# A change to a kernel

A Trainium2 kernel in raw Bass. Each change is traced through the code before it is run; then its result is given, and at the end why.

## The inputs

From the reference program:

~~~python
D_MODEL = 1024
BATCH = 1
SEQ = 512
DEPTH = 1
MEM_LEN = 256
EPS = 1e-6
SSD_HEADS = 16
SSD_HEAD_DIM = 64
SSD_WIDTH = SSD_HEADS * SSD_HEAD_DIM
SSD_GROUPS = 4
SSD_STATE = 128
CONV_WIDTH = 4
SSD_CHUNK = 128
CONV_CH = SSD_WIDTH + 2 * SSD_GROUPS * SSD_STATE
DA_HEADS = 8
DA_HEAD_DIM = 64
DA_V_DIM = 2 * DA_HEAD_DIM
DA_WIDTH = DA_HEADS * DA_V_DIM
Q_BLOCK = 128
NUM_BUCKETS = 32
MAX_DISTANCE = 128
IN_SIZES = (SSD_WIDTH, CONV_CH, SSD_HEADS, DA_WIDTH, DA_WIDTH, DA_WIDTH)
IN_WIDTH = SSD_WIDTH + CONV_CH + SSD_HEADS + 3 * DA_WIDTH
MIX_WIDTH = SSD_WIDTH + DA_WIDTH
CROSS_HEADS = 4
CROSS_HEAD_DIM = D_MODEL // CROSS_HEADS
D_FF = 2816
N_ATTN_HEADS = 8
HEAD_DIM = 64
ATTN_WIDTH = N_ATTN_HEADS * HEAD_DIM
CONV_GROUPS = 8
CONV_WIDTH_2 = 512
CONV_K = 3
D_FF_2 = 4 * D_MODEL
PLE_DIM = 256
SPLIT_SIZES = (ATTN_WIDTH, ATTN_WIDTH, ATTN_WIDTH, CONV_WIDTH_2, CONV_WIDTH_2, CONV_WIDTH_2, D_MODEL, D_MODEL)
D_IN = sum(SPLIT_SIZES)
_drawn_inputs = setup_inputs
def setup_inputs(seed=0):
    out = dict(first_inputs(seed))
    for name, value in second_inputs(seed + 1).items():
        if name != "x":
            out[name + "_2"] = value
    return out
def setup_inputs(seed=0):
    import zlib
    import numpy as np
    out = dict(_drawn_inputs(seed))
    spreads = {}
    factors = {'norm_ffn1_w': 3.701,
     'conv_b': 5.553,
     'd_skip': 5.176,
     'ssd_norm_w': 3.892,
     'subln_w': 4.89,
     'norm_cross_w': 8.0,
     'norm_mem_w': 8.0,
     'norm_ffn2_w': 6.735,
     'g_ple_2': 23.659}
    for name, (base, spread) in spreads.items():
        noise = np.random.default_rng([zlib.crc32(name.encode()), seed]).standard_normal(out[name].shape)
        drawn = base * np.exp(spread * noise) if base else spread * noise
        out[name] = __import__('jax').numpy.asarray(drawn.astype(out[name].dtype))
    for name, factor in factors.items():
        out[name] = (out[name] * factor).astype(out[name].dtype)
    return out
~~~

## The kernel

This version passes the check below. Parts that the changes do not touch are left out, as marked.

~~~python
from contextlib import ExitStack
import numpy as np
import concourse.bass as bass
from concourse import mybir
F32 = mybir.dt.float32
F32R = mybir.dt.float32r
ALU = mybir.AluOpType
ACT = mybir.ActivationFunctionType
AX_X = mybir.AxisListType.X
ds = bass.ds
P = 128
S = 512
TT = S // P
D = 1024
# ... lines 15 to 24 left out
NEG = -3.0e38
MASK = 1.0e30
SH, SHD, SG, SN = 16, 64, 4, 128
GH = SH // SG
# ... lines 29 to 76 left out
def build(nc, wstream, xT, memT, pT, cols_d, rows_d, wdt_d, relb_d, consts_d, onehot_d, pen_d, out):
    ctx = ExitStack()
    with ctx:
        sems = {}
        def sem(name):
            if name not in sems:
                sems[name] = ctx.enter_context(nc.semaphore(name))
            return sems[name]
# ... lines 85 to 102 left out
        def tok(a):
# ... lines 104 to 126 left out
        square = fixed("square", [S])
        rfin_row = fixed("rfin_row", [S])
# ... lines 129 to 137 left out
        rstd_col = fixed("rstd_col", [TT])
# ... lines 139 to 145 left out
        def at(name, kb, shape, dt=F32):
            off = REGION + int(kb * 1024)
            size = int(np.prod(shape)) * 4
            assert off + size <= REGION_END, (name, off + size - REGION_END)
            return nc.alloc_sbuf_tensor_at(name, [P] + shape, dt, offset=off)
        ident, tri_le, ones, flip, neg_ge, neg_ones, tri_lt = (consts[:, i * P:(i + 1) * P] for i in range(7))
# ... lines 152 to 168 left out
        sumsq2 = at("sumsq2", 88, [S])
        square2 = at("square2", 90, [S])
        z_tok = at("z_tok", 0, [TT, D])
        bc = at("bc", 16, [8, S])
        xs_tok = at("xs_tok", 32, [TT, D])
        xs_T = at("xs_T", 48, [8, S])
        conv_in = at("conv_in", 92.5, [S + 3])
        conv_acc = at("conv_acc", 88.5, [S])
        dt_pre = at("dt_pre", 70.5, [TT, SH])
        dt_T = at("dt_T", 64, [S])
        dt_exp = at("dt_exp", 70.75, [TT, SH])
        dt_ln = at("dt_ln", 71, [TT, SH])
        dt = at("dt", 71.25, [TT, SH])
        a_row = at("a_row", 71.5, [SH])
        la = at("la", 71.75, [TT, SH])
        cum = at("cum", 72, [TT, SH])
        ecum = at("ecum", 72.5, [TT, SH])
        to_end = at("to_end", 72.75, [TT, SH])
        e_end = at("e_end", 73, [TT, SH])
        c_dec = at("c_dec", 73.25, [TT, SH])
        cb_m = at("cb_m", 74.5, [2, P])
        b_tok = at("b_tok", 75.5, [2, P])
# ... lines 191 to 196 stand in the diff
        y_a = at("y_a", 92.5, [GH, SHD])
        y_b = at("y_b", 93.5, [GH, SHD])
        y_c = at("y_c", 94.5, [GH, SHD])
        ysq_tmp = at("ysq_tmp", 69, [GH * SHD])
        ys_hi = at("ys_hi", 16, [DC, S], F32R)
        ys_lo = at("ys_lo", 32, [DC, S], F32R)
        q_T = at("q_T", 48, [AH, S])
        k_T = at("k_T", 64, [AH, S])
        v_tok = at("v_tok", 80, [TT, D])
        NB = P * (1 + 2 + 3 + 4)
        def in_gx(name, kb, shape):
            assert kb * 1024 + int(np.prod(shape)) * 4 <= 2 * DC * S * 4
            return nc.alloc_sbuf_tensor_at(name, [P] + shape, F32, offset=GX_HI + int(kb * 1024))
        prob = in_gx("prob", 4, [2, 2, NB])
        w_T = in_gx("w_T", 24, [NB])
        o_sq = in_gx("o_sq", 29, [S])
        lam_tmp = in_gx("lam_tmp", 29, [SHD])
        rsum = in_gx("rsum", 31, [2, 8])
        rrec = in_gx("rrec", 31.125, [2, 8])
        amin = in_gx("amin", 31.25, [2, 8])
        o_root = in_gx("o_root", 31.5, [TT * AH])
        o_rstd = in_gx("o_rstd", 31.625, [TT * AH])
# ... lines 219 to 226 left out
        bias_h = [square, rfin_row]
# ... lines 228 to 257 left out
        cacc = square
# ... lines 259 to 266 left out
        br_b = at("br_b", 90, [S])
        br_m = at("br_m", 92, [S])
        y_o2 = at("y_o2", 0, [DC, S])
        post_sq = at("post_sq", 56, [DC, S])
        early_sq = at("early_sq", 2, [4, HT])
        def post_square(name, idx):
            a, m = divmod(idx, DC)
            return early_sq[:, idx, :] if name == "pmlp" and idx < 4 else post_sq[:, m, tok(a)]
        post_sum = rfin_row
        up_hi = at("up_hi", 16, [HC, S], F32R)
        up_lo = at("up_lo", 48, [HC, S], F32R)
        f_acc = at("f_acc", 80, [DC, S])
        up_t = at("up_t", 0, [S])
        up_a = at("up_a", 2, [S])
        p_T = at("p_T", 4, [2, S])
        p_hi = at("p_hi", 8, [2, S], F32R)
        p_lo = at("p_lo", 12, [2, S], F32R)
        ple_t = at("ple_t", 16, [2, S])
        ple_g = at("ple_g", 20, [2, S])
        PLE_BANK = {0: 2, 1: 3, 2: 4, 3: 5, 4: 3, 5: 4, 6: 5, 7: 0}
        PROJ_BANK = {0: 0, 1: 1, 2: 6, 3: 2, 4: 1, 5: 6, 6: 2, 7: 3}
        PLE_UNIT = {m: UNIT0["ple2a"] + n for m, n in enumerate((0, 1, 2, 3, 6, 7, 9, 10))}
        PROJ_UNIT = {j: UNIT0["ple2a"] + n for j, n in enumerate((4, 5, 8, 11))}
# ... lines 290 to 295 stand in the diff
        unit_lo = sem("unit_lo")
        unit_done = sem("unit_done")
        tile_free = sem("tile_free")
        def wait(eng, s, value):
            if not isinstance(value, int) or value > 0:
                eng.wait_ge(s, value)
        def blocks(eng, n, body, peel=0):
            for i in range(peel):
                body(i)
            if n - peel == 1:
                body(n - 1)
            elif n > peel:
                with eng.Fori(peel, n) as i:
                    body(i)
        SIDE = 28
        KP = KH // 2
        def side_tiles(p, slot):
            n = 2 + 6 * p + 2 * slot
            return tuple(i for i in (n, n + 1) if i < SIDE)
        SIDE_BANK = [1, 0] + [0, 1, 0, 1, 0, 1] + [0, 1, 1, 0, 1, 0] * 3 + [0, 1]
        def side_before(n):
            same = [i for i in range(n) if SIDE_BANK[i] == SIDE_BANK[n]]
            return same[-1] + 1 if same else 0
# ... lines 319 to 333 left out
        def _(pool):
            def split_unit(r, s, parts=4):
                pool.wait_ge(unit_hi, r * RING + (s + 1))
                for q in range(parts):
                    part = slice(q * UNIT // 4, (q + 1) * UNIT // 4)
                    ins = nc.gpsimd.tensor_tensor(w_lo[:, s, part], w_raw[:, s, part], w_hi[:, s, part].bitcast(F32),
                                                  ALU.subtract)
                ins.then_inc(unit_lo, 1)
# ... lines 342 to 345 left out
            def post_sums(name, a, e):
                for idx in range(a, e):
                    h = tok(idx // DC)
# ... lines 349 to 378 left out
        def _(pe):
# ... lines 380 to 385 left out
            def tiles(stage, rhs, chunks, body, peel=0, ready=None, n=S, hooks=(), banks=2, together=1, count=0):
# ... lines 387 to 389 left out
                def block_of(i):
# ... lines 391 to 405 left out
                    for j in range(start, body):
                        T = TILE0[stage] + i * body + j
                        wait(pe, tile_free, T - banks + 1)
# ... lines 409 to 422 left out
            def split_tail(stage, rhs, chunks, hooks):
# ... lines 424 to 426 left out
                for a in range(2):
                    for j in range(count):
# ... lines 429 to 435 left out
                        for k in range(chunks):
# ... lines 437 to 439 left out
                            mm = products(U % RING, k % UC, bank[n % 2][:, 0:HT], [r[:, tok(a)] for r in rhs(k)],
# ... lines 441 to 447 left out
            def group_by_halves(stage, name, hooks):
                at_block = dict(hooks)
                def part(a, k, j):
                    if a == 0 and k == 0:
                        pe.wait_ge(unit_lo, UNIT0[stage] + j + 1)
                    mm = products((UNIT0[stage] + j) % RING, k, bank[2 + j][:, tok(a)],
                                  [r[:, tok(a)] for r in gx(k)], k == 0, k == DC - 1)
# ... lines 455 to 487 left out
            def half_norm(name, summed, a):
                def stat():
                    pe.wait_ge(sem("summed"), sum_count(summed, SQUARES[summed] + 1 - (0 if a else SPLIT["o2" if summed == "o2" else "down_b"][1])))
                    for t in range(2):
                        mm = nc.tensor.matmul(bank[7 - a][:, t:t + 1], sumsq[:, (2 * a + t) * P:(2 * a + t + 1) * P],
                                              ones[:, 0:1], start=True, stop=True)
                    mm.then_inc(norm_sem("stat"), 1)
                def row():
                    pe.wait_ge(norm_sem("col"), norm_count("col", f"{name}{a}", 1))
                    for t in range(2):
                        mm = nc.tensor.matmul(bank[7 - a][:, t * P:(t + 1) * P],
                                              rstd_col[:, 2 * a + t:2 * a + t + 1].to_broadcast([P, P]), ident,
# ... lines 500 to 502 left out
            def token_group(stage, g, lhs, n_tiles, group, order_of=(2, 3, 4, 5), between=None):
                for u in range(4):
                    U = UNIT0[stage] + 4 * g + u
                    pe.wait_ge(unit_lo, U + 1)
                    for t in range(n_tiles):
                        if u == 0 and group:
                            pe.wait_ge(sem("token_free"), group - n_tiles + t + 1)
# ... lines 510 to 520 left out
                    if between:
                        between(4 * g + u)
            def norm_hooks(name, summed, stats=1, together=1):
                def stat():
# ... lines 525 to 532 left out
                    for s in range(stats):
                        src = sumsq2 if s else post_sum if summed in POSTS else sumsq
                        for t in range(TT):
                            mm = nc.tensor.matmul(bank[7][:, s * TT + t:s * TT + t + 1], src[:, t * P:(t + 1) * P],
                                                  ones[:, 0:1], start=True, stop=True)
                    mm.then_inc(norm_sem("stat"), 1)
                def row():
                    pe.wait_ge(norm_sem("col"), norm_count("col", name, 1))
                    for t in range(TT):
                        mm = nc.tensor.matmul(bank[7][:, t * P:(t + 1) * P],
                                              rstd_col[:, t:t + 1].to_broadcast([P, P]), ident, start=True, stop=True)
                    mm.then_inc(norm_sem("row"), 1)
                    if stats == 2:
                        pe.wait_ge(norm_sem("ready"), norm_count("ready", name, 1))
                        for t in range(TT):
                            mm = nc.tensor.matmul(bank[7][:, t * P:(t + 1) * P],
                                                  root_col[:, TT + t:TT + t + 1].to_broadcast([P, P]), ident,
# ... lines 550 to 565 left out
            mm.then_inc(sem("brow_sum"), 1)
            ffn("ffn1", "n_ffn1", "load")
            tiles("xbc", gx, DC, 4, peel=1, ready=gx_ready("ffn1_out"), hooks=norm_hooks("n_mix", "ffn1_out"))
            pe.wait_ge(sem("wdt_lo"), 1)
            for k in range(DC):
                nc.tensor.matmul(bank[6][0:SH, :], wdt_hi[:, k, :], gx_hi[:, k, :], start=(k == 0), stop=False)
                nc.tensor.matmul(bank[6][0:SH, :], wdt_hi[:, k, :], gx_lo[:, k, :], start=False, stop=False)
                mm = nc.tensor.matmul(bank[6][0:SH, :], wdt_lo[:, k, :], gx_hi[:, k, :], start=False,
                                      stop=(k == DC - 1))
            mm.then_inc(sem("dt_mm"), 1)
            def turn_x(j):
                pe.wait_ge(sem("xbc_silu"), j + 1)
                wait(pe, sem("xs_copied"), j - 1)
                for t in range(TT):
                    mm = nc.tensor.transpose(bank[j % 2][:, t * P:(t + 1) * P],
                                             xs_T[:, j, t * P:(t + 1) * P], ident)
                mm.then_inc(sem("xs_turned"), 1)
            def between_z(u):
                if u == 0:
                    pe.wait_ge(tile_free, TILE0["q"])
                    pe.wait_ge(sem("dt_copied"), 1)
                    for t in range(TT):
                        mm = nc.tensor.transpose(bank[6][:, t * SH:(t + 1) * SH], dt_T[0:SH, t * P:(t + 1) * P],
# ... lines 589 to 616 stand in the diff
                if t > 0:
                    wait(pe, sem("cell_done"), n - SG + 1)
                    mm = nc.tensor.matmul(bank[4 + b][:, 2 * P:4 * P], bc[:, SG + g, t * P:(t + 1) * P],
                                          state[:, g, :, :], start=True, stop=True)
                mm = nc.tensor.matmul(bank[6 + b][:, 0:2 * P], b_tok[:, b, :], xdte[:, b, :, :],
                                      start=True, stop=True)
                mm.then_inc(sem("cell_y"), 1)
            def q_half(n):
                c, half = n // 2, n % 2
                if half == 0:
                    pe.wait_ge(unit_lo, UNIT0["q"] + c + 1)
                    pe.wait_ge(tile_free, TILE0["q"] + c)
                for k in range(4 * half, 4 * half + 4):
                    mm = products((UNIT0["q"] + c) % RING, k, bank[0][:, :], gx(k), k == 0, k == DC - 1)
                if half == 1:
                    mm.then_inc(unit_done, 1)
# ... lines 633 to 639 stand in the diff
                    q_half(n)
                if n > 0:
                    ssd_back(n - 1)
            def turn_y(j):
                if j == 0:
                    pe.wait_ge(sem("y_norm"), TT * SG)
                wait(pe, sem("ys_lo"), j - 1)
                for t in range(TT):
                    mm = nc.tensor.transpose(bank[6 + j % 2][:, t * P:(t + 1) * P],
                                             z_tok[:, t, j * P:(j + 1) * P], ident)
                mm.then_inc(sem("ys_turned"), 1)
            pe.wait_ge(tile_free, TILE0["k"])
            tiles("k", gx, DC, 4)
            for g in range(2):
                token_group("v", g, (gx_hi, gx_lo), TT, 8 + 4 * g, between=turn_y)
            pe.wait_ge(sem("token_free"), 16)
            pe.wait_ge(tile_free, TILE0["mix_ssd"])
            def ssd_part(h, ks):
                if ks[0] == 0:
                    pe.wait_ge(unit_lo, UNIT0["mix_ssd"] + h + 1)
                    pe.wait_ge(tile_free, TILE0["mix_ssd"] + h)
                for k in ks:
                    mm = products((UNIT0["mix_ssd"] + h) % RING, k, bank[1][:, :], (ys_hi[:, k, :], ys_lo[:, k, :]),
# ... lines 663 to 665 left out
            def score(h, i, c):
                n = h * 8 + i * 2 + c
                wait(pe, sem("score_read"), n - 2)
# ... lines 669 to 671 left out
            def turn(h):
# ... lines 673 to 676 left out
                for j in range(TT):
                    for i in range(j, TT):
                        base = 2 * P * (j == 3)
                        mm = nc.tensor.transpose(
                            bank[5 + min(j, 2)][:, base + (i - j) * P:base + (i - j + 1) * P],
                            prob[:, h % 2, 0, P * (i * (i + 1) // 2 + j):P * (i * (i + 1) // 2 + j + 1)], ident)
                mm.then_inc(sem("turned"), 1)
            def values(h):
                pe.wait_ge(sem("wT_dve"), 2 * (h + 1))
                pe.wait_ge(sem("wT_act"), h + 1)
                wait(pe, sem("o_nrmd"), h if h < AH - 1 else h - 1)
                wait(pe, sem("o_copied"), h)
# ... lines 689 to 696 left out
            def head_stat(h):
# ... lines 698 to 702 left out
                for t in range(TT):
                    mm = nc.tensor.matmul(bank[STAT_BANK[h]][:, STAT_AT + t:STAT_AT + t + 1],
                                          o_sq[:, t * P:(t + 1) * P], ones[:, 0:1], start=True, stop=True)
                mm.then_inc(sem("o_stat"), 1)
            def head_row(h):
                pe.wait_ge(sem("o_col"), h + 1)
                for t in range(TT):
                    mm = nc.tensor.matmul(bank[ROW_BANK[h]][:, t * P:(t + 1) * P],
                                          o_rstd[:, h * TT + t:h * TT + t + 1].to_broadcast([P, P]), ident,
# ... lines 712 to 760 left out
            def m_stat():
                pe.wait_ge(sem("m_sum"), DC + 1)
                for t in range(MT):
                    mm = nc.tensor.matmul(bank[6][:, t:t + 1], m_sum[:, t * P:(t + 1) * P], ones[:, 0:1],
                                          start=True, stop=True)
                mm.then_inc(sem("m_stat"), 1)
            def m_rows():
                pe.wait_ge(sem("m_col"), 1)
                for t in range(MT):
                    mm = nc.tensor.matmul(bank[6][:, t * P:(t + 1) * P], m_rstd[:, t:t + 1].to_broadcast([P, P]),
                                          ident, start=True, stop=True)
# ... lines 772 to 795 left out
            pe.wait_ge(sem("token_free"), 20)
# ... lines 797 to 803 left out
            def x_score(n):
                hd, i = n // TT, n % TT
                wait(pe, sem("x_exp"), n - 1)
# ... lines 807 to 812 left out
            def x_turn(n):
                hd, i = n // TT, n % TT
                pe.wait_ge(sem("x_prob"), n + 1)
                if i == 0:
                    wait(pe, sem("x_pT"), 2 * hd)
                for kk in range(MT):
                    mm = nc.tensor.transpose(bank[5 + kk][:, i * P:(i + 1) * P],
                                             px[:, n % 4, kk * P:(kk + 1) * P], ident)
                mm.then_inc(sem("x_turned"), 1)
            def x_values(hd):
                pe.wait_ge(sem("x_pT"), 2 * (hd + 1))
                for e in range(2):
                    wait(pe, sem("ox_lo"), 2 * hd + e - 1)
# ... lines 826 to 858 left out
            def stick_z(p):
                wait(pe, sem("w_exp"), 2 * p)
# ... lines 861 to 884 left out
            def stick_values(h):
                pe.wait_ge(sem("w_masked"), h + 1)
                if h % 2 == 0:
                    pe.wait_ge(tile_free, TILE0["conv2"] + side_tiles(h // 2 + 1, 0)[0] + 1)
                    wait(pe, sem("o2_lo"), h // 2)
# ... lines 890 to 897 left out
            pe.wait_ge(sem("token_free"), 24)
# ... lines 899 to 984 left out
        def _(act):
            chain = [0]
            def link(ins):
                chain[0] += 1
                ins.then_inc(sem("act_chain"), 1)
                act.wait_ge(sem("act_chain"), chain[0])
            def round_unit(v, j):
# ... lines 992 to 998 left out
                wait(act, unit_done, v - RING + 1)
                nc.scalar.copy(w_hi[:, j, :], w_raw[:, j, :]).then_inc(unit_hi, 1)
# ... lines 1001 to 1006 left out
            def norm(name, stats=1, width=D):
                act.wait_ge(norm_sem("stat"), norm_count("stat", name, 1))
                if stats == 1:
                    ins = nc.scalar.activation(root_col[:, 0:TT], bank[7][:, 0:TT], ACT.Sqrt, bias=eps_col[:, :],
                                               scale=1.0 / width)
                else:
                    ins = nc.scalar.activation(root_col[:, :], bank[7][:, 0:2 * TT], ACT.Copy, scale=1.0 / width)
                ins.then_inc(norm_sem("root"), 1)
            def next_operand(stage, weight, i, j, m, T, src, src_ready):
                act.wait_ge(src_ready, T)
                act.wait_ge(sem("summed"), sum_count(stage, m + 1))
                nc.scalar.activation(square[:, :], tile_of(src, m), ACT.Square).then_inc(sem("squared"), 1)
# ... lines 1019 to 1035 left out
            def token_evac(stage, g, dst, scale, n_tiles, func, factor, between=None):
                act.wait_ge(*factor)
                for u in range(4):
                    ahead(stage, 0, 4, 4 * g + u)
                    if between:
                        between(4 * g + u)
                act.wait_ge(unit_done, UNIT0[stage] + 4 * g + 4)
                for t in range(n_tiles):
                    nc.scalar.activation(dst[:, t, g * S:(g + 1) * S], bank[2 + t][:, :], func,
                                         scale=scale[:, t:t + 1]).then_inc(sem("token_free"), 1)
            def ffn(name, norm_name, weight, out_peel=0):
                def block_of(i):
                    for j in range(2):
# ... lines 1049 to 1056 left out
                        nc.scalar.activation(ff_silu[:, :], ff_gate[:, :], ACT.Silu).then_inc(sem("ffn_silu"), 1)
# ... lines 1058 to 1060 left out
                        nc.scalar.copy(tile_of(ff_hi, c), ff_act[:, :]).then_inc(sem("ffn_act_hi"), 1)
                blocks(act, FC // 2, block_of, peel=1)
                residual_stage(f"{name}_out", weight, 3) if name == "ffn1" else final_residual()
            def final_residual():
                def block_of(i):
                    for j in range(4):
# ... lines 1067 to 1071 left out
                        nc.scalar.activation(square[:, :], tile_of(x, m), ACT.Square)\
# ... lines 1073 to 1086 left out
            for dst, src in ((consts[:, :], consts_d), (wdt[:, :, :], wdt_d),
                             (rows[:, :], bass.AP(rows_d.tensor, 0, [[0, P], [1, NROWS]]))):
# ... lines 1089 to 1093 left out
            for m in range(DC):
# ... lines 1095 to 1099 left out
                nc.scalar.activation(square[:, :], x[:, m, :], ACT.Square).then_inc(sem("squared"), 1)
# ... lines 1101 to 1103 left out
            nc.scalar.copy(wdt_hi[:, :, :], wdt[:, :, :]).then_inc(sem("wdt_hi"), 1)
            act.wait_ge(sem("brow_out"), 16)
            act.dma_start(bias_t, bass.AP(bias_r.tensor, 0, [[BIAS_W + 1, AH], [0, P], [1, BIAS_W + 1]]))\
               .then_inc(sem("bias_spread"), 16)
            ffn("ffn1", "n_ffn1", "norm_mix_w")
            def xbc(x_part):
                def block_of(i):
                    for j in range(4):
                        c = i * 4 + j
                        ahead("xbc", i, 4, j)
                        if first(i) and j == 0:
                            norm("n_mix")
                        act.wait_ge(sem("xbc_conv"), c * 4 + 4)
                        dst = tile_of(xs_T, c) if x_part else tile_of(bc, c - 8)
                        nc.scalar.activation(dst, conv_acc[:, :], ACT.Silu).then_inc(sem("xbc_silu"), 1)
                return block_of
            for i in range(2):
                xbc(True)(i)
            with act.Fori(2, 4) as i:
                xbc(False)(i)
            z_factor = (norm_sem("col"), norm_count("col", "n_mix", 1))
            token_evac("z", 0, z_tok, rstd_col, TT, ACT.Silu, z_factor)
            act.wait_ge(sem("dt_clamped"), 1)
            link(nc.scalar.activation(dt_exp[:, :, :], dt_exp[:, :, :], ACT.Exp))
# ... lines 1128 to 1152 stand in the diff
                    wait(act, sem("y_squared"), n - 2)
                    nc.scalar.activation(ysq_tmp[:, :], z_tok[:, t, g * 256:(g + 1) * 256], ACT.Square,
                                         accum_out=y_sq[:, n - 2:n - 1]).then_inc(sem("y_squared"), 1)
            act.wait_ge(sem("y_squared"), TT * SG)
            nc.scalar.activation(y_root[:, :], y_sq[:, :], ACT.Sqrt, bias=eps_col[:, :], scale=1.0 / 256)\
              .then_inc(sem("y_rooted"), 1)
            def load_bias(h):
                act.dma_start(bias_h[h % 2][:, :], bass.AP(bias_t.tensor, h * P * (BIAS_W + 1) + P - 1, [[BIAS_W, P], [1, S]]))\
                   .then_inc(sem(f"bias_in{h % 2}"), 16)
            act.wait_ge(sem("summed"), sum_count("ffn1_out", DC + 1))
            act.wait_ge(sem("bias_spread"), 16)
            load_bias(0)
            load_bias(1)
            just_round("k")
            v_factor = (norm_sem("col"), norm_count("col", "n_mix", 1))
            def round_y(j):
                act.wait_ge(sem("ys_turned"), j + 1)
                nc.scalar.activation(ys_hi[:, j, :], bank[6 + j % 2][:, :], ACT.Copy,
                                     scale=col("ssd_norm_w", j)).then_inc(sem("ys_hi"), 1)
            for g in range(2):
                token_evac("v", g, v_tok, rstd_col, TT, ACT.Copy, v_factor, between=round_y)
            act.wait_ge(sem("lam_dots"), 2)
            nc.scalar.activation(lam[:, 2:4], lam[:, 0:2], ACT.Exp).then_inc(sem("lam_exp"), 1)
            def exps(h, n0, n1):
                for n in range(n0, n1):
                    i, c = n // 2, n % 2
                    act.wait_ge(sem("score_read"), h * 8 + n + 1)
                    seg = prob[:, h % 2, c, P * (i * (i + 1) // 2):P * ((i + 1) * (i + 2) // 2)]
                    nc.scalar.activation(seg, seg, ACT.Exp, bias=amin[:, h % 2, c * 4 + i:c * 4 + i + 1], scale=-1.0,
                                         accum_out=rsum[:, h % 2, c * 4 + i:c * 4 + i + 1])\
                      .then_inc(sem("exped"), 1)
            def high(h):
                act.wait_ge(sem("o_nrmd"), h + 1)
                nc.scalar.copy(o_hi[:, h, :], o_nrm[:, h % 2, :]).then_inc(sem("o_hi"), 1)
            for h in range(AH + 1):
                if h < AH:
                    exps(h, 0, 3)
                if h > 0:
                    act.wait_ge(sem("turned"), h)
                    wait(act, sem("o_mm"), h - 1)
                    nc.scalar.copy(w_T[:, 0:S], bank[5][:, :]).then_inc(sem("wT_act"), 1)
# ... lines 1194 to 1203 left out
                if h > 0:
                    act.wait_ge(sem("o_copied"), h)
                    wait(act, sem("o_stat"), h - 1)
# ... lines 1207 to 1221 left out
            for g in range(2):
                token_evac("cv", g, vx, m_rstd, MT, ACT.Copy, (sem("m_col"), 1))
# ... lines 1224 to 1227 left out
            for n in range(XH * TT + 4):
                if n < XH * TT:
                    act.wait_ge(sem("x_min"), n + 1)
                    wait(act, sem("x_turned"), n - 3)
                    nc.scalar.activation(px[:, n % 4, :], bank[2 + n % 2][:, 0:ML], ACT.Exp,
                                         bias=xmin[:, n:n + 1], scale=-1.0, accum_out=xsum[:, n:n + 1])\
                      .then_inc(sem("x_exp"), 1)
                if n > 3 and (n - 4) % TT == TT - 1:
                    for e in range(2):
                        c = 2 * ((n - 4) // TT) + e
                        act.wait_ge(sem("ox_mm"), c + 1)
                        nc.scalar.copy(ox_hi[:, c, :], bank[7 - 3 * e][:, :]).then_inc(sem("ox_hi"), 1)
# ... lines 1240 to 1251 left out
            token_evac("v2", 0, v2_tok, rstd_col, TT, ACT.Copy, (norm_sem("col"), norm_count("col", "n_fin", 1)))
            def side(n):
                ahead("conv2", 0, SIDE, n)
                if n % 3 == 0 and 0 < n <= 12:
                    c = n // 3 - 1
                    act.wait_ge(sem("cv_out"), c + 1)
                    nc.scalar.copy(cv_hi[:, c, :], cacc[:, :]).then_inc(sem("cv_hi"), 1)
            side(0)
            side(1)
            nc.scalar.copy(stick_r[:, :, :], consts[:, 4 * P:6 * P].rearrange("p (a b) -> p a b", a=2))\
              .then_inc(sem("stick_r"), 1)
            for p in range(KP + 1):
                if p < KP:
                    for h in (2 * p, 2 * p + 1):
                        for bk, z in enumerate(by_bank(sp_buf[h % 2])):
                            act.wait_ge(sem("z_clamped"), 3 * h + bk + 1)
                            nc.scalar.activation(z, z, ACT.Exp).then_inc(sem("z_exped"), 1)
# ... lines 1269 to 1273 left out
                if p > 0:
                    act.wait_ge(sem("o2_mm"), 2 * p)
                    nc.scalar.copy(o2_hi[:, p - 1, :], bank[0][:, :]).then_inc(sem("o2_hi"), 1)
                if p < KP:
                    for h in (2 * p, 2 * p + 1):
                        act.wait_ge(sem("sp_masked"), h + 1)
                        wait(act, sem("o2_mm"), h - 1)
                        nc.scalar.copy(sp_hi[h % 2][:, :], sp_buf[h % 2][:, :]).then_inc(sem("sp_hi"), 1)
# ... lines 1282 to 1285 left out
                if p < KP:
                    for h in (2 * p, 2 * p + 1):
                        act.wait_ge(sem("c_mm"), h + 1)
                        for bk in range(3):
                            n = S if bk < 2 else 2 * P
                            ins = nc.scalar.activation(w_buf[h % 2][:, bk * S:bk * S + n],
                                                       bank[2 + 3 * (h % 2) + bk][:, 0:n], ACT.Exp)
                        ins.then_inc(sem("w_exp"), 1)
# ... lines 1294 to 1300 left out
            with act.Fori(0, 2) as i:
                for j in range(4):
# ... lines 1303 to 1305 left out
                    nc.scalar.copy(tile_of(gx_hi, c), br_m[:, :]).then_inc(sem("gx_hi_done"), 1)
            def whole_square(stage, name, src, m):
                act.wait_ge(tile_free, TILE0[stage] + m + 1)
                act.wait_ge(sem("summed"), sum_count(name, m + 1))
                nc.scalar.activation(square[:, :], tile_of(src, m), ACT.Square).then_inc(sem("squared"), 1)
            def half_square(stage, name, src, a, j):
# ... lines 1312 to 1317 left out
                nc.scalar.activation(square[:, 0:HT], src[:, start + j, tok(a)], ACT.Square)\
# ... lines 1319 to 1323 left out
            def post(name, weight, idxs):
                for idx in idxs:
                    a, m = divmod(idx, DC)
                    act.wait_ge(sem(f"{name}_x"), idx + 1)
                    nc.scalar.activation(gx_hi[:, m, tok(a)], x[:, m, tok(a)], ACT.Copy, scale=col(weight, m))\
# ... lines 1329 to 1331 left out
                    nc.scalar.activation(post_square(name, idx), x[:, m, tok(a)], ACT.Square)\
# ... lines 1333 to 1353 left out
            def up_stage(stage, half):
                def block_of(i):
                    for j in range(4):
# ... lines 1357 to 1364 left out
                        nc.scalar.copy(tile_of(up_hi, c), up_a[:, :]).then_inc(sem("up_hi"), 1)
# ... lines 1366 to 1371 left out
            for k in range(2):
                nc.scalar.copy(p_hi[:, k, :], p_T[:, k, :]).then_inc(sem("p_hi"), 1)
# ... lines 1374 to 1397 left out
            for m in range(DC):
                act.wait_ge(tile_free, TILE0["ple2a"] + m + 1)
                wait(act, sem("proj_out"), m - 1)
# ... lines 1401 to 1404 left out
        def _(dve):
            chain = [0]
            def link(ins):
                chain[0] += 1
                ins.then_inc(sem("dve_chain"), 1)
# ... lines 1410 to 1413 left out
            def norm_column(name):
                dve.wait_ge(norm_sem("root"), norm_count("root", name, 1))
                nc.vector.reciprocal(rstd_col[:, :], root_col[:, 0:TT]).then_inc(norm_sem("col"), 1)
# ... lines 1417 to 1422 left out
            def add_square(stage, m):
                dve.wait_ge(sem("squared"), square_count(stage, m + 1))
                dve.wait_ge(sem("summed"), sum_count(stage, m + 1))
                nc.vector.tensor_tensor(sumsq[:, :], sumsq[:, :], square[:, :], ALU.add).then_inc(sem("summed"), 1)
# ... lines 1427 to 1450 left out
            def scaled_tiles(stage, dst, count, scale=None, body=4, row=None, first=0):
                def block_of(i):
                    for j in range(body):
# ... lines 1454 to 1457 left out
                        if scale is None:
                            ins = nc.vector.tensor_tensor(tile_of(dst, c), src, r, ALU.mult)
                        else:
                            ins = nc.vector.scalar_tensor_tensor(out=tile_of(dst, c), in0=src, scalar=scale, in1=r,
                                                                 op0=ALU.mult, op1=ALU.mult)
                        ins.then_inc(tile_free, 1)
# ... lines 1464 to 1530 left out
            def conv_block(i):
                for j in range(4):
# ... lines 1533 to 1536 left out
                    wait(dve, sem("xbc_conv"), c * 4)
# ... lines 1538 to 1540 left out
                    wait(dve, sem("xbc_silu"), c)
# ... lines 1542 to 1548 left out
            blocks(dve, 4, conv_block, peel=1)
            dve.wait_ge(sem("setup_in"), 16 * 3)
            dve.wait_ge(sem("dt_mm"), 1)
            nc.vector.tensor_copy(dt_T[0:SH, :], bank[6][0:SH, :]).then_inc(sem("dt_copied"), 1)
            dve.wait_ge(sem("dt_turned"), 1)
            bias = rows[:, ROWS["dt_bias"]:ROWS["dt_bias"] + SH]
            for t in range(TT):
                ins = nc.vector.scalar_tensor_tensor(out=dt_pre[:, t, :], in0=bank[6][:, t * SH:(t + 1) * SH],
                                                     scalar=rstd_col[:, t:t + 1], in1=bias,
                                                     op0=ALU.mult, op1=ALU.add)
            link(ins)
            nc.vector.tensor_scalar(dt_exp[:, :, :], dt_pre[:, :, :], 40.0, None, ALU.min)\
              .then_inc(sem("dt_clamped"), 1)
            def copy_x(j):
                dve.wait_ge(sem("xs_turned"), j + 1)
                nc.vector.tensor_copy(xs_tok[:, :, j * P:(j + 1) * P],
                                      bank[j % 2][:, :].rearrange("p (t c) -> p t c", t=TT))\
                  .then_inc(sem("xs_copied"), 1)
            for j in range(5):
                copy_x(j)
            dve.wait_ge(sem("dt_lned"), 1)
            dve.wait_ge(sem("a_exp"), 1)
            link(nc.vector.tensor_tensor(dt[:, :, :], dt_ln[:, :, :], dt_pre[:, :, :], ALU.max))
# ... lines 1572 to 1585 stand in the diff
            def cell(buf, t, g):
                return buf[:, t, g * 256:(g + 1) * 256].rearrange("p (r c) -> p r c", r=GH)
            def ssd_front(n):
                t, g, b = n // SG, n % SG, n % 2
                hs = slice(g * GH, (g + 1) * GH)
                dve.wait_ge(sem("cell_a"), n + 1)
# ... lines 1592 to 1598 stand in the diff
                nc.vector.tensor_tensor(mix_m[:, b, :, :], decay[:, b, :, :],
                                        cb_m[:, b, :].unsqueeze(1).to_broadcast([P, GH, P]),
                                        ALU.mult).then_inc(sem("cell_m"), 1)
            def ssd_back(n):
                t, g, b = n // SG, n % SG, n % 2
                hs = slice(g * GH, (g + 1) * GH)
                r4 = lambda ap: ap.rearrange("p (r c) -> p r c", r=GH)
                wait(dve, sem("cell_done"), n)
                skip = rows[:, ROWS["d_skip"] + g * GH:ROWS["d_skip"] + (g + 1) * GH]
                nc.vector.tensor_tensor(y_a[:, :, :], cell(xs_tok, t, g), heads(skip), ALU.mult)\
                  .then_inc(sem("y_step"), 1)
                dve.wait_ge(sem("cell_y"), n + 1)
                dve.wait_ge(sem("y_step"), 4 * n + 1)
                nc.vector.tensor_tensor(y_b[:, :, :], r4(bank[4 + b][:, 0:256]), y_a[:, :, :], ALU.add)\
                  .then_inc(sem("y_step"), 1)
                if t > 0:
                    nc.vector.tensor_tensor(y_c[:, :, :], r4(bank[4 + b][:, 256:512]), heads(ecum[:, t, hs]),
                                            ALU.mult).then_inc(sem("y_step"), 1)
                    dve.wait_ge(sem("y_step"), 4 * n + 3)
                    nc.vector.tensor_tensor(y_b[:, :, :], y_b[:, :, :], y_c[:, :, :], ALU.add)\
                      .then_inc(sem("y_step"), 1)
                    link(nc.vector.tensor_tensor(state[:, g, :, :], state[:, g, :, :], heads(c_dec[:, t, hs]),
                                                 ALU.mult))
# ... lines 1622 to 1626 left out
                z = cell(z_tok, t, g)
                nc.vector.tensor_tensor(z, z, y_b[:, :, :], ALU.mult).then_inc(sem("cell_done"), 1)
            dve.wait_ge(sem("xs_copied"), 8)
            for n in range(TT * SG + 1):
                if n < TT * SG:
# ... lines 1632 to 1642 left out
            def scale_y(n):
                t, g = n // SG, n % SG
                z = z_tok[:, t, g * 256:(g + 1) * 256]
# ... lines 1646 to 1672 left out
            def normed(h):
                dve.wait_ge(sem("o_row"), h + 1)
                wait(dve, sem("o_lo"), h - 1)
# ... lines 1676 to 1682 left out
            def weights_copied(h):
                dve.wait_ge(sem("turned"), h + 1)
                wait(dve, sem("o_mm"), h)
# ... lines 1686 to 1690 left out
            def combine(h, beside=None):
# ... lines 1692 to 1698 left out
                for i in range(TT):
# ... lines 1700 to 1703 left out
                    ins = nc.vector.scalar_tensor_tensor(out=p0, in0=p1, scalar=ratio[:, b, i:i + 1], in1=p0,
                                                         op0=ALU.mult, op1=ALU.add)
                ins.then_inc(sem("diffed"), 1)
# ... lines 1707 to 1767 left out
            for n in range(XH * TT + 5):
                if n > 2 and (n - 3) % TT == TT - 1 and n - 3 < XH * TT:
                    hd = (n - 3) // TT
                    dve.wait_ge(sem("x_turned"), n - 2)
                    wait(dve, sem("ox_mm"), 2 * hd)
# ... lines 1773 to 1798 left out
            nc.vector.tensor_tensor(rstd_col[:, :], fin[:, 24:28], fin[:, 28:32], ALU.mult)\
# ... lines 1800 to 1803 left out
            link(nc.vector.tensor_copy(rfin_row[:, :], bank[7][:, :]))
# ... lines 1805 to 1842 left out
            for p in range(KP + 1):
                pair = (2 * p, 2 * p + 1) if p < KP else ()
                for h in pair:
                    wait(dve, sem("c_mm"), h - 1)
# ... lines 1847 to 1852 left out
                for h in pair:
# ... lines 1854 to 1859 left out
                    for j in range(TT):
                        v = sp_buf[b][:, diag[j]:diag[j] + P]
                        ins = nc.vector.tensor_tensor(v, v, tri_lt, ALU.mult)
                    ins.then_inc(sem("sp_masked"), 1)
                for n in side_tiles(p, 0)[1:]:
                    side(n)
                for h in pair:
                    nc.vector.tensor_tensor(x[:, h, :], x[:, h, :], rfin_row[:, :], ALU.mult).then_inc(sem("x1"), 1)
# ... lines 1868 to 1879 left out
                for h in pair:
                    dve.wait_ge(sem("w_exp"), h + 1)
                    for j in range(TT):
                        w = w_buf[h % 2][:, diag[j]:diag[j] + P]
                        ins = nc.vector.scalar_tensor_tensor(out=w, in0=w, scalar=-NEG, in1=tri_lt, op0=ALU.min,
                                                             op1=ALU.mult)
                    ins.then_inc(sem("w_masked"), 1)
# ... lines 1887 to 1903 left out
            def add_half(name, stage, a, j):
# ... lines 1905 to 1908 left out
                nc.vector.tensor_tensor(sumsq[:, tok(a)], sumsq[:, tok(a)], square[:, 0:HT], ALU.add)\
# ... lines 1910 to 1917 left out
            def half_column(name, a):
                dve.wait_ge(norm_sem("root"), norm_count("root", f"{name}{a}", 1))
                nc.vector.reciprocal(rstd_col[:, 2 * a:2 * a + 2], root_col[:, 2 * a:2 * a + 2])\
                  .then_inc(norm_sem("col"), 1)
            def post(name, norm_name, weight, next_weight, src, idxs):
                def low(idx):
                    a, m = divmod(idx, DC)
                    dve.wait_ge(sem("gx_hi_done"), gx_count(name, idx + 1))
                    nc.vector.scalar_tensor_tensor(out=gx_lo[:, m, tok(a)], in0=x[:, m, tok(a)],
                                                   scalar=col(next_weight, m), in1=gx_hi[:, m, tok(a)].bitcast(F32),
                                                   op0=ALU.mult, op1=ALU.subtract).then_inc(sem("gx_lo_done"), 1)
                for idx in idxs:
# ... lines 1930 to 1933 left out
                    wait(dve, sem(f"{name}_x"), idx)
                    link(nc.vector.scalar_tensor_tensor(out=pn, in0=src[:, m, tok(a)], scalar=col(weight, m), in1=row,
                                                        op0=ALU.mult, op1=ALU.mult))
                    nc.vector.tensor_tensor(x[:, m, tok(a)], pn, x[:, m, tok(a)], ALU.add)\
# ... lines 1938 to 1944 left out
            def o2_half(a, j):
                src, m, freed = half_ready("o2", a, j)
                nc.vector.tensor_copy(y_o2[:, m, tok(a)], src).then_inc(freed, 1)
# ... lines 1948 to 1997 left out
            def down_half(a, j):
                src, m, freed = half_ready("down_b", a, j)
                fm = f_acc[:, m, tok(a)]
# ... lines 2001 to 2050 left out
def _shape_constants():
    i = np.arange(P)
    f = np.float32
    m = [np.eye(P, dtype=f), (i[:, None] <= i[None, :]).astype(f), np.ones((P, P), f), np.eye(P, dtype=f)[::-1],
         -(i[:, None] >= i[None, :]).astype(f), -np.ones((P, P), f), (i[:, None] < i[None, :]).astype(f)]
# ... lines 2056 to 2061 left out
def kernel(**inputs):
# ... lines 2063 to 2110 left out
    for name in list(arrays):
        arrays[name] = np.ascontiguousarray(arrays[name])
        args.append(nc.dram_tensor(name, arrays[name].shape, F32, kind="ExternalInput").ap())
    args.append(nc.dram_tensor("outT", (D, S), F32, kind="ExternalOutput").ap())
# ... lines 2115 to 2117 left out
~~~

## The check

Each version is built for the chip and then run in the instruction-level simulator with its race detector on. The run must end, and the outputs must be finite and agree with the reference within bounds. A version can fail by a data race, a semaphore race, a deadlock, NaN or inf, wrong values, a read of memory that it has not written, or a refusal by the build. The simulator fills memory that was never written with NaN and refuses most reads of bytes that still belong to an earlier tile.

## Change 1, to the kernel above

~~~diff
--- before.py
+++ after.py
@@ -191,6 +191,8 @@
         decay = at("decay", 76.5, [2, GH, P])
         mix_m = at("mix_m", 80.5, [2, GH, P])
         seg = at("seg", 64, [2, GH, P])
+        cum_T = at("cum_T", 64, [TT, P])
+        cum_row = [square, rfin_row]
         state = at("state", 84.5, [SG, GH, SHD])
         xdt = at("xdt", 88.5, [2, GH, SHD])
         xdte = at("xdte", 90.5, [2, GH, SHD])
@@ -290,6 +292,7 @@
         ple_o = at("ple_o", 36, [DC, S])
         bank = [ctx.enter_context(nc.psum_tensor(f"bank{i}", [P, S], F32)) for i in range(8)]
         bias_r = nc.dram_tensor("bias_rows", (AH, BIAS_W + 1), F32, kind="Internal").ap()
+        cum_r = nc.dram_tensor("cum_rows", (TT, SH, P), F32, kind="Internal").ap()
         bias_t = nc.dram_tensor("bias_spread", (AH, P, BIAS_W + 1), F32, kind="Internal").ap()
         unit_raw = [sem(f"unit_raw{i}") for i in range(RING)]
         unit_hi = sem("unit_hi")
@@ -589,28 +592,31 @@
                                                  ident[0:SH, 0:SH])
                     mm.then_inc(sem("dt_turned"), 1)
                 turn_x(u)
+                if u == 6:
+                    pe.wait_ge(sem("la_ready"), 1)
+                    nc.tensor.matmul(bank[7][:, 0:TT * SH], tri_le, la[:, :, :], start=True, stop=True)
+                    nc.tensor.matmul(bank[7][:, TT * SH:2 * TT * SH], ones, la[:, :, :], start=True, stop=True)\
+                      .then_inc(sem("cum_mm"), 1)
+                    for t in range(TT):
+                        mm = nc.tensor.matmul(bank[6][0:SH, t * P:(t + 1) * P], la[:, t, :], tri_le, start=True,
+                                              stop=True)
+                    mm.then_inc(sem("cum_T_mm"), 1)
             for g in range(2):
                 token_group("z", g, (gx_hi, gx_lo), TT, 4 * g, between=between_z)
-            pe.wait_ge(sem("la_ready"), 1)
-            nc.tensor.matmul(bank[7][:, 0:TT * SH], tri_le, la[:, :, :], start=True, stop=True)
-            nc.tensor.matmul(bank[7][:, TT * SH:2 * TT * SH], ones, la[:, :, :], start=True, stop=True)\
-              .then_inc(sem("cum_mm"), 1)
             def ssd_front(n):
                 t, g, b = n // SG, n % SG, n % 2
                 tok = slice(t * P, (t + 1) * P)
-                wait(pe, sem("cell_a_read"), 2 * n)
+                wait(pe, sem("cell_a_read"), n)
+                wait(pe, sem("b_copied"), n)
                 nc.tensor.matmul(bank[1][:, 0:P], bc[:, g, tok], bc[:, SG + g, tok], start=True, stop=True)
                 nc.tensor.transpose(bank[1][:, P:2 * P], bc[:, g, tok], ident).then_inc(sem("cell_a"), 1)
-                wait(pe, sem("decayed"), n - 1)
-                for r in range(GH):
-                    h = g * GH + r
-                    mm = nc.tensor.matmul(bank[2 + b][:, r * P:(r + 1) * P],
-                                          la[:, t, h:h + 1].to_broadcast([P, P]), tri_le, start=True, stop=True)
-                mm.then_inc(sem("cell_b"), 1)
             def ssd_back(n):
                 t, g, b = n // SG, n % SG, n % 2
                 pe.wait_ge(sem("cell_m"), n + 1)
+                pe.wait_ge(sem("b_copied"), n + 1)
                 wait(pe, sem("cell_done"), n - 1)
+                if n < 2:
+                    pe.wait_ge(sem("token_free"), 7 + n)
                 for r in range(GH):
                     mm = nc.tensor.matmul(bank[4 + b][:, r * SHD:(r + 1) * SHD], mix_m[:, b, r, :],
                                           xdt[:, b, r, :], start=True, stop=True)
@@ -633,7 +639,7 @@
             pe.wait_ge(sem("xs_copied"), 8)
             pe.wait_ge(sem("xbc_silu"), 16)
             pe.wait_ge(sem("cum_read"), 1)
-            pe.wait_ge(sem("token_free"), 8)
+            pe.wait_ge(sem("cum_T"), 1)
             for n in range(TT * SG + 1):
                 if n < TT * SG:
                     ssd_front(n)
@@ -1128,25 +1134,41 @@
             nc.scalar.activation(dt_ln[:, :, :], dt_exp[:, :, :], ACT.Ln, bias=1.0).then_inc(sem("dt_lned"), 1)
             nc.scalar.activation(a_row[:, :], rows[:, ROWS["a_log"]:ROWS["a_log"] + SH], ACT.Exp)\
               .then_inc(sem("a_exp"), 1)
-            token_evac("z", 1, z_tok, rstd_col, TT, ACT.Silu, z_factor)
-            act.wait_ge(sem("cum_read"), 1)
-            nc.scalar.activation(ecum[:, :, :], cum[:, :, :], ACT.Exp).then_inc(sem("decay_exp"), 1)
-            nc.scalar.activation(e_end[:, :, :], to_end[:, :, :], ACT.Exp).then_inc(sem("decay_exp"), 1)
-            nc.scalar.activation(c_dec[:, :, :], c_dec[:, :, :], ACT.Exp).then_inc(sem("decay_exp"), 1)
+            def load_row(n):
+                t, g, b = n // SG, n % SG, n % 2
+                act.dma_start(cum_row[b][:, :], bass.AP(cum_r.tensor, (t * SH + g * GH) * P, [[0, P], [1, GH * P]]))\
+                   .then_inc(sem(f"cum_in{b}"), 16)
+            def decay_factors(u):
+                if u == 7:
+                    act.wait_ge(sem("cum_T"), 1)
+                    act.dma_start(cum_r.rearrange("t h s -> h t s"), cum_T[0:SH, :, :]).then_inc(sem("cum_out"), 16)
+                    act.wait_ge(sem("cum_read"), 1)
+                    nc.scalar.activation(ecum[:, :, :], cum[:, :, :], ACT.Exp).then_inc(sem("decay_exp"), 1)
+                    nc.scalar.activation(e_end[:, :, :], to_end[:, :, :], ACT.Exp).then_inc(sem("decay_exp"), 1)
+                    nc.scalar.activation(c_dec[:, :, :], c_dec[:, :, :], ACT.Exp).then_inc(sem("decay_exp"), 1)
+                    act.wait_ge(sem("cum_out"), 16)
+                    load_row(0)
+                    load_row(1)
+            token_evac("z", 1, z_tok, rstd_col, TT, ACT.Silu, z_factor, between=decay_factors)
             for n in range(TT * SG + 2):
                 if n < TT * SG:
                     t, g, b = n // SG, n % SG, n % 2
                     if n % 2 == 1:
                         ahead("q", 0, 4, n // 2)
-                    act.wait_ge(sem("cell_b"), n + 1)
+                    act.wait_ge(sem(f"cum_in{b}"), 16 * (n // 2 + 1))
                     wait(act, sem("cell_m"), n - 1)
                     for r in range(GH):
                         h = g * GH + r
-                        ins = nc.scalar.activation(seg[:, b, r, :], bank[2 + b][:, r * P:(r + 1) * P], ACT.Relu,
+                        ins = nc.scalar.activation(seg[:, b, r, :], cum_row[b][:, r * P:(r + 1) * P], ACT.Relu,
                                                    bias=cum[:, t, h:h + 1], scale=-1.0)
                     link(ins)
+                    if n + 2 < TT * SG:
+                        load_row(n + 2)
                     nc.scalar.activation(decay[:, b, :, :], seg[:, b, :, :], ACT.Exp, scale=-1.0)\
                       .then_inc(sem("decayed"), 1)
+                    act.wait_ge(sem("cell_a"), n + 1)
+                    wait(act, sem("cell_y"), n - 1)
+                    nc.scalar.copy(b_tok[:, b, :], bank[1][:, P:2 * P]).then_inc(sem("b_copied"), 1)
                 if n > 1:
                     t, g = (n - 2) // SG, (n - 2) % SG
                     act.wait_ge(sem("cell_done"), n - 1)
@@ -1572,14 +1594,18 @@
             nc.vector.scalar_tensor_tensor(out=la[:, :, :], in0=dt[:, :, :], scalar=-1.0,
                                            in1=a_row[:, :].unsqueeze(1).to_broadcast([P, TT, SH]),
                                            op0=ALU.mult, op1=ALU.mult).then_inc(sem("la_ready"), 1)
-            for j in range(5, 8):
+            for j in range(5, 7):
                 copy_x(j)
+            dve.wait_ge(sem("cum_T_mm"), 1)
+            nc.vector.tensor_copy(cum_T[0:SH, :, :], bank[6][0:SH, :].rearrange("h (t s) -> h t s", t=TT))\
+              .then_inc(sem("cum_T"), 1)
             dve.wait_ge(sem("cum_mm"), 1)
             r3 = lambda ap: ap.rearrange("p (t h) -> p t h", t=TT)
             link(nc.vector.tensor_copy(cum[:, :, :], r3(bank[7][:, 0:TT * SH])))
             nc.vector.tensor_copy(c_dec[:, :, :], r3(bank[7][:, TT * SH:2 * TT * SH]))
             nc.vector.tensor_tensor(to_end[:, :, :], r3(bank[7][:, TT * SH:2 * TT * SH]), cum[:, :, :],
                                     ALU.subtract).then_inc(sem("cum_read"), 1)
+            copy_x(7)
             dve.wait_ge(sem("decay_exp"), 3)
             def heads(ap):
                 return ap.unsqueeze(2).to_broadcast([P, GH, SHD])
@@ -1592,7 +1618,6 @@
                 wait(dve, sem("cell_y"), n - 1)
                 nc.vector.tensor_tensor(cb_m[:, b, :], bank[1][:, 0:P], tri_le, ALU.mult)\
                   .then_inc(sem("cell_a_read"), 1)
-                nc.vector.tensor_copy(b_tok[:, b, :], bank[1][:, P:2 * P]).then_inc(sem("cell_a_read"), 1)
                 link(nc.vector.tensor_tensor(xdt[:, b, :, :], cell(xs_tok, t, g), heads(dt[:, t, hs]), ALU.mult))
                 nc.vector.tensor_tensor(xdte[:, b, :, :], xdt[:, b, :, :], heads(e_end[:, t, hs]), ALU.mult)
                 dve.wait_ge(sem("decayed"), n + 1)
~~~

### Trace

**Step 1. The hunks in order.**
- Allocation: `cum_T` at 64 KiB, `[4,128]`, 2 KiB; `cum_row = [square, rfin_row]`.
- DRAM: `cum_r` of `(4,16,128)`.
- PE, z stage: the cum matmuls move to `u == 6` (bank 7). Four new matmuls write `bank[6][0:16]`, semaphore `cum_T_mm`.
- PE front: `cell_a_read` waits `n`, new wait `b_copied` `n`; the `cell_b` matmuls into banks 2/3 are gone. PE back: waits `b_copied`, and `token_free` 7+n for n<2.
- PE pre-loop: `token_free` 8 becomes `cum_T` 1.
- ACT: `load_row`, `decay_factors` at u 7, seg read from `cum_row`, b_tok copy from `bank[1]`.
- DVE: cum_T copy, `copy_x(7)` moved, b_tok copy removed.

**Step 2. Do the new matmuls give the old numbers?** `la[:, t, :]` is [128,16] stationary and `tri_le` moving, so out[h,s] = sum over k<=s of la[k,t,h]. The removed code computed the same sum broadcast over 128 rows. The store through `"t h s -> h t s"` matches source `[16,4,128]`. `load_row` starts at `(t*SH + g*GH)*P` and reads 512 elements: heads 4g..4g+3, each 128 long. For n=6 (t=1, g=2) the offset is (16+8)*128 = 3072, correct. `cum_row[b][:, r*P:(r+1)*P]` then picks head g*4+r. The values agree.

**Step 3. Banks 6 and 7 at u == 6.** Bank 6 held the dt transposes, which DVE reads for `dt_pre` before it issues `la_ready`. Bank 7 held n_mix rows, used by the earlier DVE conv blocks. `pe.wait_ge(sem("la_ready"), 1)` follows both. The four column groups each use `start=True` and none accumulates, so clearing the bank's bits does no harm. SSD later writes banks 6 and 7 only after `cum_read` and `cum_T`. Both banks are safe.

**Step 4. Does the move to u == 6 deadlock?** `la_ready` needs `dt_lned` and `a_exp`. ACT issues those after the g=0 evacuation and `dt_clamped`, before any g=1 `ahead`. PE supplied `dt_turned` at u=0. `turn_x(6)` needs `xs_copied` 5, given by copies 0..4. DVE then runs copies 5 and 6, which need `xs_turned` 7, issued before PE's wait on `la_ready`. `turn_x(7)` needs 6 copies, so copy 5 suffices, and `copy_x(7)` may come after `cum_read`. ACT at u=7 waits for `cum_T` and `cum_read`, both of which lead back to PE's u=6. The body of `ahead` is left out; its visible wait, `unit_done` v-RING+1, concerns earlier units, and PE's u=7 does not wait for decay factors. No cycle appears.

**Step 5. cum_T, dt_T and seg share 64 KiB.** dt_T's reader is PE, and DVE has waited for `dt_turned`. The store of cum_T waits for `cum_T`. ACT writes seg only after `act.wait_ge(sem("cum_out"), 16)`, so the DMA has finished reading. The same wait makes every `cum_r` byte written before `load_row(0)`. That line closes two questions.

**Step 6. square and rfin_row.** The printed earlier reader of `square` is DVE's `add_square`. ACT's wait for `cum_T` comes far later in DVE order. Any earlier use of `rfin_row` in left-out lines cannot be checked; its printed uses (`post_sum`, `bias_h`, final norm) are later. `load_row(n+2)` follows `link(ins)`, and ACT is strict FIFO, so the four reads have ended. `load_bias` comes after the n=15 link and the loop. Semaphores: n=0 waits 16, n=2 waits 32, n=14 waits 128, with one transfer in flight per `cum_in{b}`. No partial count can mislead the wait.

**Step 7. The z evacuation wait.** g=1 raises `token_free` to 5, 6, 7, 8 for banks 2..5. Back(0) writes bank 4 after 7, back(1) writes bank 5 after 8. Cell 2 reads z half 1 on DVE after `cell_y` 3, behind PE's wait for 8. The replacement covers both hazards.

**Step 8. b_tok's new writer.** At n ACT waits `cell_y` n-1, so cells 0..n-2 have finished reading `b_tok[:, b]`. PE reads after `b_copied` n+1. For n=0: front(0), seg, decay, copy, back(0). For n=7: front(7) needs `cell_a_read` 7 and `b_copied` 7, both given by cell 6, which needs only front(6) and back(4). For n=15, back(15) has `b_copied` 16 and `cell_m` 16, so the k stage's later write to bank 1 is also ordered. There is no deadlock and no ordinary overwrite.

**Step 9. Who reads bank 1, and when?** After `cell_a` n+1, DVE runs `tensor_tensor(cb_m[:, b, :], bank[1][:, 0:P], tri_le, ...)`. ACT, after the same `cell_a` n+1, runs `nc.scalar.copy(b_tok[:, b, :], bank[1][:, P:2 * P])`. Does anything order these two? ACT's waits before its copy are `cum_in`, `cell_m` n-1, its own chain in `link(ins)`, `cell_a` n+1 and `cell_y` n-1, and at odd n those of `ahead`; none needs DVE's cb_m of cell n. DVE's waits before cb_m are `cell_a` n+1 and `cell_y` n-1; none needs `b_copied` n+1. DVE's `decayed` n+1 wait comes after cb_m, and ACT does not wait for `cell_a_read`. PE's two waits order only the next write against both reads.

The columns differ, 0..127 against 128..255, but both lie in one 2 KiB bank across all four quadrants. The Trainium skill's PSUM page says ScalarE-read against VectorE-read on one bank × quadrant raises the collision, disjoint columns included, with wrong data for the readers. Before the change both reads were on DVE, in one queue. The overlap depends on timing: DVE may arrive late after back(n-2), while ACT arrives after four Relus and an Exp. It is unordered on all sixteen cells.

**Step 10. Operand legality.** ACT reads PSUM and writes SBUF in fp32, DVE copies a 16-partition PSUM slice, and DMA touches only SBUF and DRAM. All are legal.

**Step 11. Weighing.** Values, counts, deadlock and memory reuse all come out clean. The one opening is bank 1, read by ACT and DVE with no edge between them. It is a PSUM bank conflict by the chip's rule, although no byte is both read and written, so a detector that looks only for a write would let it through. The forecast is a bank conflict, held with moderate confidence. If the version passes instead, the riskiest new access is the broadcast load into `square`, closed by `link(ins)`.

Verdict before the run: it fails with a data race (chance of passing: 50 in 100).

### Result

The version failed with a data race.

~~~text
PsumBankConflict: PSUM bank conflict (core 0): Activation READ(bank1) and the earlier DVE READ(bank1) both use PSUM bank 1, partitions 0-31, and nothing orders them: the earlier instruction is DVE instruction #240 and engine Activation is only synchronized with DVE instructions through #239.
Prior Instruction I-12089 : DVE TensorTensor wait:S[cell_a]>=1 out=[dt.float32@cb_m_101_set:[[256, 128], [1, 128]]] in=[dt.float32@bank1_set:[[512, 128], [1, 128]], dt.float32@consts_58_set+128:[[896, 128], [1, 128]]] op=AluOpType.mult  update:S[cell_a_read]++1
Current Instruction I-9354 : ACT TensorCopy wait:S[cell_a]>=1 out=[dt.float32@b_tok_102_set:[[256, 128], [1, 128]]] in=[dt.float32@bank1_set+128:[[512, 128], [1, 128]]]  update:S[b_copied]++1
~~~

## Trying a fix

Step 9 found this: DVE #240 is the cb_m multiply reading bank1 columns 0..127, and ACT's b_tok copy reads from +128 after the same cell_a >= 1, synchronized only through #239. ACT must wait for that multiply's own increment, cell_a_read n + 1.

~~~diff
--- before.py
+++ after.py
@@ -1167,5 +1167,5 @@
                     nc.scalar.activation(decay[:, b, :, :], seg[:, b, :, :], ACT.Exp, scale=-1.0)\
                       .then_inc(sem("decayed"), 1)
-                    act.wait_ge(sem("cell_a"), n + 1)
+                    act.wait_ge(sem("cell_a_read"), n + 1)
                     wait(act, sem("cell_y"), n - 1)
                     nc.scalar.copy(b_tok[:, b, :], bank[1][:, P:2 * P]).then_inc(sem("b_copied"), 1)
~~~

DVE raises cell_a_read once per cell, after its read and after cell_a, so ACT's copy follows both; the next PE write waits for b_copied, which orders the next DVE read too. No cycle appears: cb_m of cell n needs front(n) and back(n-2), neither of which needs b_copied n+1, and decayed n+1 is issued before ACT's new wait. The remaining risk is a hidden earlier user of square or rfin_row in left-out lines. Chance of passing: 85 in 100.

The patched version passed the check.

The run confirms that ACT's wait for `cell_a_read` n+1 orders the two reads, and the check found no deadlock or other fault behind them; nothing was run on a chip. The patch cures the fault. It gives up the overlap of the two bank 1 reads and makes ACT's copy wait for DVE's `cb_m` multiply. A wait for `b_copied` n+1 before that multiply would order them the other way round; that was not run.

## Why change 1 failed

Two engines may not access one PSUM bank in the same quadrant at the same time, even when both only read and their columns are disjoint. The rule comes from the Trainium skill's PSUM page. Before the change both reads stood in DVE's single queue, which kept them apart. On a chip the harm comes when the reads overlap: the page reports error 1004 and mostly wrong data for colliding readers. Whether they overlap in this kernel's timing was not run.

The trace in hindsight. Step 9 decided it, and it holds. Step 11's doubt whether a checker would object to two reads is settled: it does. Step 4's freedom from deadlock rested partly on the unseen body of `ahead`, and step 6 on unseen uses of `rfin_row`. The patched version keeps both the move to u == 6 and the loads into `cum_row`, and the check found no fault in them there.

To carry over. When one of two PSUM reads moves to another engine, check that something orders it against the read left behind if both use the same bank and quadrant, even at disjoint columns. A wait that holds only the producer's next write does not do that.
